# A change to a kernel

A Trainium2 kernel in raw Bass. Each change is traced through the code before it is run; then its result is given, and at the end why.

## The inputs

From the reference program:

~~~python
D_MODEL = 1024
BATCH = 1
SEQ = 512
DEPTH = 2
DEC_BATCH = 8
DEC_SEQ = 8
PAST_LEN = 512
PAGE_SIZE = 128
HEAD_DIM = 64
ML_HEADS = 4
RW_HEADS = 4
NSA_HEADS = 8
NSA_KV_HEADS = 2
NSA_GROUP = NSA_HEADS // NSA_KV_HEADS
ML_WIDTH = ML_HEADS * HEAD_DIM
RW_WIDTH = RW_HEADS * HEAD_DIM
NSA_WIDTH = NSA_HEADS * HEAD_DIM
KV_WIDTH = NSA_KV_HEADS * HEAD_DIM
MIX_WIDTH = ML_WIDTH + RW_WIDTH + NSA_WIDTH
ML_CHUNK = 64
ML_CONV = 4
ML_NORM_EPS = 1e-6
RW_LORA_W = 64
RW_LORA_A = 64
RW_LORA_G = 128
RW_GN_EPS = 64e-5
CMP_LEN = 32
CMP_STRIDE = 16
CMP_HID = 128
SEL_BLOCK = 64
SEL_TOPN = 8
WINDOW = 512
Q_BLOCK = 64
ROPE_THETA = 10000.0
D_FF = 2816
N_EXPERTS = 8
TOP_K = 2
D_EXP = 1408
RMS_EPS = 1e-6
NEG = -1e30
SEL_NEG = -1e9
FORCE_BONUS = 1e3
ML_COLS = 4 * ML_WIDTH + 2 * ML_HEADS
RW_COLS = 3 * RW_WIDTH + RW_LORA_W + RW_LORA_A + RW_LORA_G
NSA_COLS = NSA_WIDTH + 6 * KV_WIDTH + 3 * NSA_HEADS
N_IN = ML_COLS + RW_COLS + NSA_COLS
~~~

The reference program's inputs, by name, type and shape:

~~~text
x_prompt: float32 [1, 512, 1024]
x_sample: float32 [8, 8, 1024]
cache_nsa_kv: float32 [2, 40, 128, 4, 2, 64]
cache_win_kv: float32 [2, 8, 512, 2, 2, 64]
state_mlstm_C: float32 [2, 8, 4, 64, 64]
state_mlstm_n: float32 [2, 8, 4, 64]
state_mlstm_m: float32 [2, 8, 4]
state_mlstm_conv: float32 [2, 8, 3, 512]
state_rwkv_S: float32 [2, 8, 4, 64, 64]
state_rwkv_shift: float32 [2, 8, 1024]
page_table: int32 [8, 4]
norm_mix_w: float32 [2, 1024]
w_in: float32 [2, 1024, 3360]
ml_conv_w: float32 [2, 4, 512]
ml_conv_b: float32 [2, 512]
ml_b_i: float32 [2, 4]
ml_b_f: float32 [2, 4]
ml_norm_w: float32 [2, 256]
rw_mu: float32 [2, 1024]
rw_w0: float32 [2, 256]
rw_w2: float32 [2, 64, 256]
rw_a0: float32 [2, 256]
rw_a2: float32 [2, 64, 256]
rw_g2: float32 [2, 128, 256]
rw_k_k: float32 [2, 256]
rw_k_a: float32 [2, 256]
rw_r_k: float32 [2, 4, 64]
rw_ln_w: float32 [2, 256]
rw_ln_b: float32 [2, 256]
nsa_cmp_pos: float32 [2, 2, 32, 64]
nsa_cmp_w1: float32 [2, 2, 2048, 128]
nsa_cmp_w2: float32 [2, 2, 128, 64]
w_out: float32 [2, 1024, 1024]
norm_ffn_w: float32 [2, 1024]
ffn_w1: float32 [1, 1024, 2816]
ffn_w3: float32 [1, 1024, 2816]
ffn_w2: float32 [1, 2816, 1024]
moe_router: float32 [1, 1024, 8]
moe_w1: float32 [1, 8, 1024, 1408]
moe_w3: float32 [1, 8, 1024, 1408]
moe_w2: float32 [1, 8, 1408, 1024]
norm_final_w: float32 [1024]
~~~

## The kernel

This version passes the check below. Parts that the changes do not touch are left out, as marked.

~~~python
from contextlib import ExitStack
import numpy as np
import concourse.bass as bass
from concourse import mybir
F32 = mybir.dt.float32
F32R = mybir.dt.float32r
I32 = mybir.dt.int32
ALU = mybir.AluOpType
ACT = mybir.ActivationFunctionType
AX = mybir.AxisListType
P = 128
D = 1024
KD = D // P
SEQ = 512
NB = 8
TS = 8
NS_TOK = NB * TS
T = SEQ + NS_TOK
HALF = T // 2
PT = SEQ // P
TILES = [(i * P, P) for i in range(PT)] + [(SEQ, NS_TOK)]
# ... lines 22 to 25 left out
CMP = 31
# ... lines 27 to 29 left out
FC = 11
# ... lines 31 to 33 left out
CR, CWA, CRK, CRV, CG = 8, 10, 11, 13, 15
CNQ, CCK, CCV, CSK, CSV, CWK, CWV, CGATE = 16, 20, 21, 22, 23, 24, 25, 26
NCH = 27
# ... lines 37 to 45 left out
def tables():
    c = {}
    i = np.arange(P)
    c["ident"] = np.eye(P)
    c["ones"] = np.ones((P, P))
    c["onesbd"] = (i[:, None] // HD == i[None, :] // HD) * 1.0
# ... lines 52 to 60 left out
    ang = (pos[None, :] * inv[:, None]).astype(np.float32)
    c["cos"] = np.tile(np.cos(ang), (4, 1))
    c["sin"] = np.tile(np.sin(ang), (4, 1))
    up = i[:, None] <= i[None, :]
    seg = i[:, None] // TS == i[None, :] // TS
    c["tri"] = np.where(i[None, :] <= i[:, None], 0.0, NEG)
    c["mlp"] = np.where(up, 0.0, NEG)
    c["mls"] = np.where(up & seg, 0.0, NEG)
    st = i[:, None] < i[None, :]
    c["rwp"] = np.concatenate([st, up], 1) * 1.0
    c["rws"] = np.concatenate([(st & seg)[:, :64], (up & seg)[:, :64]], 1) * 1.0
# ... lines 72 to 79 stand in the diff
    c["bd65"] = np.tile((i[:, None] // HD == b65[None, :]) * 1.0, (1, 2))
    t64 = np.arange(64)
    c["segbt"] = np.tile((np.arange(NB)[:, None] == t64[None, :] // TS).reshape(1, -1), (P, 1)) * 1.0
    c["segsb"] = (i[:, None] // TS == np.arange(NB)[None, :]) * 1.0
    cm = (np.arange(CMP) * STRIDE + CLEN - 1)[None, None, :] <= (np.arange(PT)[None, :, None] * P + i[:, None, None])
    c["cm1"] = cm.reshape(P, -1) * 1.0
    c["cma"] = np.where(cm, 0.0, NEG).reshape(P, -1)
    r = i
    rb, rt = r // 32, r % TS
    col = np.arange(64)
    new = [((col[None, :] // TS == rb[:, None] + 4 * q) & (col[None, :] % TS <= rt[:, None])) for q in range(2)]
# ... lines 91 to 99 left out
    for j in range(2):
# ... lines 101 to 103 left out
        c[f"pair{j}"] = s
# ... lines 105 to 119 left out
class Chain:
    def __init__(self, eng, sem):
        self.eng, self.sem, self.n = eng, sem, 0
    def __call__(self, ins, *signals):
# ... lines 124 to 126 left out
        for s in signals:
            self.eng.sem_inc(s, 1)
class Space:
    def __init__(self, buf, start, end):
        self.buf, self.at, self.end = buf, start, end
    def take(self, *dims):
        n = int(np.prod(dims))
        assert self.at + n <= self.end, (self.at, n, self.end)
        v = self.buf[:, self.at:self.at + n]
        self.at += n
        if len(dims) == 2:
            v = v.rearrange("p (a b) -> p a b", b=dims[1])
        elif len(dims) == 3:
            v = v.rearrange("p (a b c) -> p a b c", b=dims[1], c=dims[2])
        elif len(dims) == 4:
            v = v.rearrange("p (a b c d) -> p a b c d", b=dims[1], c=dims[2], d=dims[3])
        return v
def build(nc, A):
    with ExitStack() as ctx:
# ... lines 146 to 150 left out
        def S(name):
            if name not in sems:
                part = name.startswith(FIRST)
                if part or name.startswith(SECOND):
                    if used[part] == len(shared):
                        shared.append(ctx.enter_context(nc.semaphore(f"part_{len(shared)}")))
                    sems[name] = shared[used[part]]
                    used[part] += 1
                else:
                    sems[name] = ctx.enter_context(nc.semaphore(name))
            return sems[name]
        def sb(name, cols):
            return ctx.enter_context(nc.sbuf_tensor(name, [P, cols], F32))
        ARENA = 21000
# ... lines 165 to 174 left out
        cols_buf = put_at("cols_buf", NCH * T, place["cols"])
# ... lines 176 to 187 left out
        ps_buf = ctx.enter_context(nc.psum_tensor("ps_buf", [P, 8, 512], F32))
        def tb(name, rows=None, lo=0):
            c, r, w = TAB[name]
            return tab[lo:(rows or r), c:c + w]
        ident = tb("ident")
# ... lines 193 to 198 left out
        cols = cols_buf[:, :].rearrange("p (k t) -> p k t", t=T)
        HB = h_buf[:, :].rearrange("p (m i c) -> p m i c", m=2, i=5)
# ... lines 201 to 212 left out
        prod = sm.take(2, 12)
# ... lines 214 to 222 left out
        ups = sm.take(2, 4)
        def V(name, k=0, lo=0, hi=P):
            c = VEC[name] + k
            return vec[lo:hi, c:c + 1]
        def bank(i, n=512, rows=P):
# ... lines 228 to 232 left out
        squares = cols_buf[:, 0:KD * T].rearrange("p (k t) -> p k t", t=T)
# ... lines 234 to 256 left out
        sp3 = Space(arena, 0, ARENA)
        rw_w = sp3.take(2, 256)
        ra = sp3.take(2, T)
        rg = sp3.take(2, T)
        rcum = sp3.take(2, T)
        rcumx = sp3.take(2, T)
        rkk = sp3.take(2, T)
        rk2 = sp3.take(2, T)
        KR = sp3.take(2, 2 * T)
        nbt = sp3.take(2, T)
        kht = sp3.take(2, T)
        e3 = sp3.take(2, T)
        tk_flat = sp3.take(5 * 3 * 256)
        TK = tk_flat.rearrange("p (i c) -> p i c", i=5)
# ... lines 271 to 285 stand in the diff
        def kr(j, i, which, n, lo=0, hi=P):
            o = 2 * TILES[i][0] + which * n
            return KR[lo:hi, j, o:o + n]
        sp4 = Space(arena, 0, ARENA)
        ckb = sp4.take(9, 2, 512)
        cw1 = sp4.take(CLEN, P)
        hid = sp4.take(4, 9 * CMP)
        ckT = sp4.take(9 * CMP)
        cvt = sp4.take(9, 2, HD)
        cw2 = sp4.take(2, HD)
# ... lines 296 to 308 left out
        qrot = Space(cols_buf, 0, 4 * T).take(4, T)
# ... lines 310 to 316 left out
        htmp = Space(cols_buf, 2 * FC * T, NCH * T).take(2, T)
        def raw(slot, nk):
            return arena[:, slot * UNIT:slot * UNIT + nk * P]
        def part(slot, which, nk, size=UNIT):
            a = (2 * slot + which) * size
            return whl_buf[:, a:a + nk * P]
        def split_hi(a, slot, rslot, nk, size, *sig):
            a(nc.scalar.copy(part(slot, 0, nk, size), raw(rslot, nk)), *sig)
        def split_lo(g, slot, rslot, nk, size, *sig):
            g(nc.gpsimd.tensor_tensor(part(slot, 1, nk, size), raw(rslot, nk), part(slot, 0, nk, size).bitcast(F32),
                                      ALU.subtract), *sig)
# ... lines 328 to 336 left out
        def unit_products(slot, nk, size, xh, xl, b, before=None):
            wh = part(slot, 0, nk, size).rearrange("p (k c) -> p k c", c=P)
            wl = part(slot, 1, nk, size).rearrange("p (k c) -> p k c", c=P)
            for k in range(nk):
                if before:
                    before(k)
                for n_, (w, m) in enumerate(((wh, xh), (wh, xl), (wl, xh))):
                    f_, l_ = k == 0 and n_ == 0, k == nk - 1 and n_ == 2
                    last = wide(b, w[:, k, :], m[:, k, :], f_, l_)
# ... lines 346 to 361 left out
        def norm_pe(tag):
            for k in range(KD):
                nc.tensor.wait_ge(S(tag + "_squares"), k + 1)
                last = wide(0, tb("ones"), squares[:, k, :], k == 0, k == KD - 1)
            last.then_inc(S(tag + "_sum"), 1)
        def norm_dve(v, tag, rs, w, final=False):
            ve = nc.vector
            ve.wait_ge(S(tag + "_sum"), 1)
            v(ve.tensor_scalar(halves(rs), two(0), 1.0 / D, 1e-6, ALU.mult, ALU.add), S(tag + "_mean"))
            ve.wait_ge(S(tag + "_root"), 1)
            v(ve.reciprocal(rs, rs))
            for k in range(KD + 1):
                if k < KD:
                    dst = hmix[:, k, :] if final else ntmp[:, k % 3, :]
                    v(ve.scalar_tensor_tensor(dst, x[:, k, :], w(k), rs, ALU.mult, ALU.mult),
# ... lines 377 to 429 left out
        def proj_dve(v):
# ... lines 431 to 439 left out
            def both(c):
# ... lines 441 to 519 left out
        def ml_pe():
# ... lines 521 to 534 left out
            for i, (t0, n) in enumerate(TILES):
                mask = tb("mlp" if n == P else "mls", n)[:, 0:n]
# ... lines 537 to 583 left out
        def ml_act(a):
            ac = nc.scalar
            for i, (t0, n) in enumerate(TILES):
# ... lines 587 to 592 left out
                ac.sem_inc(S("ml_D"), 1)
                if i < 4:
                    ac.wait_ge(S("ml_h"), i + 1)
        def ml_dve(v):
# ... lines 597 to 615 left out
            for i, (t0, n) in enumerate(TILES):
# ... lines 617 to 634 left out
                v(ve.tensor_tensor(HB[0:n, 0, i, :].rearrange("p (h d) -> p h d", h=4), num[:, :, 0:HD],
                                   den[0:n, 4:8].unsqueeze(2).to_broadcast([n, 4, HD]), ALU.mult))
                if i < 4:
# ... lines 638 to 642 left out
                    v(ve.tensor_tensor(Cp, Cp, tb("bd65"), ALU.mult), S("ml_state"), S("ml_h"))
                else:
                    for j in range(2):
                        v(ve.tensor_tensor(vm[0:64], v1[0:64, 4, 130 * j:130 * j + 130].unsqueeze(1).to_broadcast([64, NB, 130]),
                                           tb("segsb", 64).unsqueeze(2).to_broadcast([64, NB, 130]), ALU.mult), S("ml_vm"))
                        ve.wait_ge(S("ml_add"), 5 + j)
                        v(ve.tensor_tensor(Cs[:, j], Cs[:, j], decb[:, j, 4:12].unsqueeze(2).to_broadcast([P, NB, 130]), ALU.mult))
# ... lines 650 to 653 left out
                    ve.sem_inc(S("ml_final"), 1)
        def rwprep_pe():
# ... lines 656 to 670 left out
            for j in range(2):
                last = wide(4 + 2 * j, tb("onesbd"), e3[:, j, :])
            last.then_inc(S("rw_kk_sum"), 1)
            pe.wait_ge(S("rw_rk"), 1)
            for j in range(2):
                last = wide(2 * j, tb("onesbd"), Yb2[:, j, :])
            last.then_inc(S("rw_rk_sum"), 1)
            pe.wait_ge(S("rw_ready"), 1)
            for i, (t0, n) in enumerate(TILES):
                if i:
                    pe.wait_ge(S("rw_rows_out"), i)
                for j in range(2):
                    pe.transpose(ps_buf[0:n, 6, P * j:P * j + P], nbt[:, j, t0:t0 + n], ident)
                    pe.transpose(ps_buf[0:n, 6, 256 + P * j:256 + P * j + P], kht[:, j, t0:t0 + n], ident)
                    last = pe.transpose(ps_buf[0:n, 7, P * j:P * j + P], cols[:, CRV + j, t0:t0 + n], ident)
                last.then_inc(S("rw_rows"), 1)
        def rwprep_act(a):
# ... lines 688 to 701 left out
            ac.sem_inc(S("rw_g_out"), 1)
# ... lines 703 to 707 left out
            ac.sem_inc(S("rw_kk_len"), 1)
# ... lines 709 to 714 left out
        def rwprep_dve(v):
# ... lines 716 to 727 left out
            v(ve.tensor_tensor(nbt, rkk, e3, ALU.mult))
            for j in range(2):
                v(ve.scalar_tensor_tensor(Yb2[:, j, :], cols[:, CR + j, :], V("rk", j), rk2[:, j, :], ALU.mult, ALU.mult))
            v(ve.tensor_scalar(kht, rcumx, -float(np.exp(-0.5)), None, ALU.mult))
            ve.wait_ge(S("rw_g_out"), 1)
            ve.sem_inc(S("rw_rk"), 1)
            for j in range(2):
                v(ve.tensor_tensor_scan(rcum[:, j, :], tb("reset"), kht[:, j, :], 0.0, ALU.mult, ALU.add))
            v(ve.tensor_tensor(rcumx, rcum, kht, ALU.subtract))
            for j in range(2):
                v(ve.tensor_copy(mid[:, j, :], rcum[:, j, P // 2 - 1:SEQ:P]))
            for buf in (rcum, rcumx):
                for j in range(2):
                    w = buf[:, j, 0:SEQ].rearrange("p (c t) -> p c t", t=P)
                    v(ve.tensor_tensor(w, w, mid[:, j, :].unsqueeze(2).to_broadcast([P, PT, P]), ALU.subtract))
            ve.sem_inc(S("rw_cum"), 1)
            ve.wait_ge(S("rw_rk_sum"), 1)
            ve.wait_ge(S("rw_e3"), 1)
            def krv(j, which):
                yield KR[:, j, 0:2 * SEQ].rearrange("p (i w t) -> p i w t", w=2, t=P)[:, :, which, :], 0, SEQ
                yield KR[:, j, 2 * SEQ + which * 64:2 * SEQ + which * 64 + 64].rearrange("p (i t) -> p i t", i=1), SEQ, T
            for j in range(2):
                for dst, a0, b0 in krv(j, 0):
                    n = min(P, b0 - a0)
                    v(ve.tensor_tensor(dst, nbt[:, j, a0:b0].rearrange("p (i t) -> p i t", t=n),
                                       rcumx[:, j, a0:b0].rearrange("p (i t) -> p i t", t=n), ALU.mult))
                v(ve.tensor_tensor(halves(rcumx[:, j, :]), halves(cols[:, CRV + j, :]), two(2 * j), ALU.mult))
            v(ve.scalar_tensor_tensor(nbt, nbt, -1.0, ra, ALU.mult, ALU.mult))
            v(ve.tensor_tensor(nbt, nbt, e3, ALU.mult))
            v(ve.tensor_tensor(kht, rk2, e3, ALU.mult))
            ve.wait_ge(S("rw_e2"), 1)
            for j in range(2):
                for dst, a0, b0 in krv(j, 1):
                    n = min(P, b0 - a0)
                    v(ve.tensor_tensor(dst, cols[:, CR + j, a0:b0].rearrange("p (i t) -> p i t", t=n),
                                       rcum[:, j, a0:b0].rearrange("p (i t) -> p i t", t=n), ALU.mult))
                v(ve.tensor_copy(prod[:, j, 0:4], rcum[:, j, P - 1:SEQ:P]))
                v(ve.tensor_copy(prod[:, j, 4:12], rcum[:, j, SEQ + TS - 1:T:TS]))
            v(ve.tensor_copy(ups, prod[:, :, 0:4]))
            v(ve.tensor_tensor(ups[:, :, 0:3], ups[:, :, 0:3], midp[:, :, 1:4], ALU.mult), S("rw_ready"))
            for i, (t0, n) in enumerate(TILES):
                ve.wait_ge(S("rw_rows"), i + 1)
                v(ve.tensor_copy(TK[0:n, i, 0:512], ps_buf[0:n, 6, 0:512]))
# ... lines 771 to 934 stand in the diff
            v(ve.tensor_reduce(n64, hb, AX.X, ALU.add))
            v(ve.tensor_scalar(n64, n64, 1.0 / HD, None, ALU.mult))
            v(ve.tensor_tensor(hb, hb, n64.unsqueeze(2).to_broadcast([P, 40, HD]), ALU.subtract))
            v(ve.tensor_tensor(hsq, hb, hb, ALU.mult))
            v(ve.tensor_reduce(n64b, hsq, AX.X, ALU.add))
            v(ve.tensor_scalar(n64b[:, 0:20], n64b[:, 0:20], 1.0 / HD, 1e-6, ALU.mult, ALU.add))
            v(ve.tensor_scalar(n64b[:, 20:40], n64b[:, 20:40], 1.0 / HD, 64e-5, ALU.mult, ALU.add), S("hn_var"))
            ve.wait_ge(S("hn_root"), 1)
            v(ve.reciprocal(n64b, n64b))
            v(ve.tensor_tensor(hb, hb, n64b.unsqueeze(2).to_broadcast([P, 40, HD]), ALU.mult), S("hn_done"))
# ... lines 945 to 959 left out
        def hn_pe():
            pe = nc.tensor
            pe.wait_ge(S("hn_done"), 1)
            for m in range(2):
                for j in range(2):
                    for i, (t0, n) in enumerate(TILES):
                        b = 2 * (2 * m + j)
                        o = ps_buf[:, b, t0:t0 + n] if i < 4 else ps_buf[:, b + 1, 0:n]
                        last = pe.transpose(o, HB[0:n, m, i, P * j:P * j + P], ident[0:n, 0:n])
                    last.then_inc(S("hn_T"), 1)
        ROPED = [(CNQ, 0), (CNQ + 1, 1), (CNQ + 2, 2), (CNQ + 3, 3), (CSK, None), (CWK, None)]
        def cmp_pe():
            pe = nc.tensor
            for r_, (c, _) in enumerate(ROPED):
                if r_ >= 2:
                    pe.wait_ge(S("rope_out"), r_ - 1)
                b = 2 * (r_ % 2)
                wide(b, tb("rot"), cols[:, c, :]).then_inc(S("rope_rot"), 1)
            pe.wait_ge(S("rope_out"), 6)
            for w, c in enumerate((CSV, CWV)):
                for i, (t0, n) in enumerate(TILES):
                    o = ps_buf[0:n, 2 * w, i * P:i * P + P] if i < 4 else ps_buf[0:n, 2 * w + 1, 0:P]
                    last = pe.transpose(o, cols[:, c, t0:t0 + n], ident)
            last.then_inc(S("at_vrows"), 1)
            pe.wait_ge(S("at_gspread"), 4)
            for q in range(2):
                last = pe.matmul(ps_buf[:, 4, 24 * q:24 * q + 24], rtmp[64:88, P * q:P * q + P], ident[64:88, 64:88], start=True, stop=True)
# ... lines 987 to 989 left out
            for j in range(2):
# ... lines 991 to 994 left out
                for g in range(2):
                    lo = 64 * g
                    u = 2 * j + g
                    for p_ in range(CLEN):
                        pe.matmul(bank(2 * u, 9 * CMP), cw1[lo:lo + 64, p_, :],
                                  ckb[lo:lo + 64, :, j, p_:p_ + STRIDE * (CMP - 1) + 1:STRIDE],
                                  start=p_ == 0, stop=p_ == CLEN - 1)
                        last = pe.matmul(bank(2 * u + 1, 1), cw1[lo:lo + 64, p_, :],
                                         vec[lo:lo + 64, VEC["cpos"] + 32 * j + p_:VEC["cpos"] + 32 * j + p_ + 1],
# ... lines 1004 to 1007 left out
            for g in range(2):
                pe.matmul(ps_buf[64 * g:64 * g + 64, g, 0:9 * CMP], cw2[:, 0, :], hid[:, g, :], start=True, stop=True)
                for s_ in range(9):
                    o = ps_buf[0:CMP, 2 + 2 * g, 64 * s_:64 * s_ + 64] if s_ < 8 else ps_buf[0:CMP, 3 + 2 * g, 0:64]
                    last = pe.matmul(o, hid[:, 2 + g, CMP * s_:CMP * s_ + CMP], cw2[:, 1, :], start=True, stop=True)
# ... lines 1013 to 1019 left out
        def cmp_dve(v):
            ve = nc.vector
            for r_, (c, q) in enumerate(ROPED):
                ve.wait_ge(S("rope_rot"), r_ + 1)
                b = 2 * (r_ % 2)
                dst = cols[:, c, :] if q is None else qrot[:, q, :]
                v(ve.tensor_tensor(halves(rtmp), two(b), halves(tb("sin")), ALU.mult))
                v(ve.tensor_tensor(dst, cols[:, c, :], tb("cos"), ALU.mult))
                v(ve.tensor_tensor(dst, dst, rtmp, ALU.add), S("rope_out"))
# ... lines 1029 to 1034 left out
            for w, src in ((0, None), (1, qrot)):
                for i in range(4):
                    s_ = cols[:, CNQ + i, SEQ:T] if src is None else qrot[:, i, SEQ:T]
                    dst = qrs[:, w, :].rearrange("p (b i t) -> p b i t", i=4, t=TS)[:, :, i, :]
                    v(ve.tensor_copy(dst, s_.rearrange("p (b t) -> p b t", t=TS)))
            ve.wait_ge(S("at_vrows"), 1)
            for w, dst in enumerate((svt, wvt)):
                v(ve.tensor_copy(dst[:, 0:4, :], bank(2 * w).rearrange("p (i c) -> p i c", i=4)))
                v(ve.tensor_copy(dst[0:64, 4, :], ps_buf[0:64, 2 * w + 1, 0:P]))
            ve.wait_ge(S("at_gates"), 1)
            for q in range(2):
                v(ve.tensor_tensor(sg24, ps_buf[:, 4, 24 * q:24 * q + 24], tb("rowi"), ALU.mult))
# ... lines 1047 to 1061 left out
        def at_pe():
            pe = nc.tensor
            def scores(u):
                i, h, g, br = UNITS[u]
                lo, t0, n = 64 * g, P * i, width(u)
                if u >= 2:
                    pe.wait_ge(S("at_exp"), u - 1)
                q = (cols[lo:lo + 64, CNQ + h, t0:t0 + P] if br == 0 else qrot[lo:lo + 64, h, t0:t0 + P])
                if br == 0:
                    kk = ckT[lo:lo + 64, 8 * CMP:9 * CMP]
                    mask = tb("cma")[:, CMP * i:CMP * i + CMP]
                else:
                    kk = cols[lo:lo + 64, CSK if br == 1 else CWK, 0:n]
                    mask = tb("tri")
                pe.matmul(bank(u % 2, n), q, kk, start=True, stop=False)
                m = mask.shape[1]
                pe.matmul(ps_buf[:, u % 2, n - m:n], ident, mask, start=False, stop=True).then_inc(S("at_scores"), 1)
# ... lines 1079 to 1134 left out
        def at_dve(v):
            ve = nc.vector
            for s_ in range(NU + 2):
# ... lines 1138 to 1143 left out
                if 1 <= s_ <= NU:
# ... lines 1145 to 1153 left out
                    else:
                        ve.sem_inc(S("at_ready"), 1)
# ... lines 1156 to 1172 left out
        def sa_pe():
            pe = nc.tensor
            for u, (q, g) in enumerate(SU):
                lo = 64 * g
# ... lines 1177 to 1188 left out
                pe.transpose(ps_buf[0:CMP, 2, 0:P], Sb[:, 0, 0:CMP], ident).then_inc(S("sa_T"), 1)
# ... lines 1190 to 1193 left out
                pe.matmul(bank(5, 9), PTb[0:CMP, 0, 0, :], tb("ov"), start=True, stop=True).then_inc(S("sa_pv"), 1)
                pe.wait_ge(S("sa_imp1"), u + 1)
                pe.matmul(bank(5, 9), tb("same"), impz, start=True, stop=True).then_inc(S("sa_imp"), 1)
                for br in (1, 2):
# ... lines 1198 to 1208 left out
                    pe.transpose(ps_buf[0:64, 3, 0:P], Sb[:, 0, SEQ:T], ident).then_inc(S("sa_T"), 1)
                    pe.wait_ge(S("sa_PT"), 3 * u + br + 1)
                    for b in range(4):
                        o = ps_buf[32 * b:32 * b + 32, 4, 0:64]
                        r_ = slice(32 * b, 32 * b + 32)
# ... lines 1214 to 1221 left out
        def sa_act(a):
            ac = nc.scalar
            for u in range(4):
                for br in range(3):
                    n = CMP if br == 0 else T
                    ac.wait_ge(S("sa_max"), 3 * u + br + 1)
                    src = bank(0, CMP) if br == 0 else Sb[:, 0, :]
# ... lines 1229 to 1236 left out
        def sa_dve(v):
# ... lines 1238 to 1240 left out
            for u, (q, g) in enumerate(SU):
                for br in range(3):
                    ve.wait_ge(S("sa_scores"), 3 * u + br + 1)
                    if br == 0:
                        src = bank(0, CMP)
                    else:
                        src = Sb[:, 0, :]
# ... lines 1248 to 1265 left out
                    if br == 0:
# ... lines 1267 to 1275 left out
                        ve.sem_inc(S("sa_acc"), 1)
# ... lines 1277 to 1382 left out
        def ex_sp(e):
            for u in range(NUN):
                sync.wait_ge(S("g_raw_free"), e * NUN + (u + 1))
                src = A["w13"][e * 2 * FC + u] if u < 2 * FC else A["w2"][e * KD + (u - 2 * FC)]
                sync.dma_start(raw(u % 3, nk_of(u)), src).then_inc(S(f"g_raw_in_{u % 3}"), 16)
# ... lines 1388 to 1402 left out
        def ex_pe(e):
            pe = nc.tensor
            for u in range(NUN):
                pe.wait_ge(S("g_w_ready"), e * NUN + (u + 1))
                if u < 2 * FC:
# ... lines 1408 to 1414 left out
                    if u == 1:
                        pe.wait_ge(S("g_gate_row"), e + 1)
                        wide(6, tb("ones")[0:8, :], cTe[0:8, :]).then_inc(S("g_gate"), 1)
# ... lines 1418 to 1444 left out
        def iteration_ends(eng, tag):
            eng.drain().then_inc(S(tag + "_arrived"), 1)
            eng.wait_ge(S(tag + "_go"), 1)
            eng.sem_inc(S(tag + "_left"), 1)
        def clear(tag):
# ... lines 1450 to 1463 left out
            sync.sem_inc(S(tag + "_go"), 1)
# ... lines 1465 to 1469 left out
        with nc.Block() as block:
            @block.vector
            def _(eng):
# ... lines 1473 to 1476 left out
                eng.sem_inc(S("g_out_free"), FREE_OUT)
                eng.sem_inc(S("g_h"), 2)
# ... lines 1479 to 1552 left out
            def _(eng):
                eng.wait_ge(S("g_in"), 80)
                eng.sem_inc(S("g_unit_done"), FREE_PARTS)
# ... lines 1556 to 1581 left out
            def _(eng):
# ... lines 1583 to 1587 left out
                eng.sem_inc(S("g_raw_free"), FREE_RAW)
                with eng.Fori(0, DEPTH) as l:
                    one = lambda name, k: A[name][bass.ds(k, 1)]
                    def ld(dst, name, k, sem):
                        eng.dma_start(dst, A[name][k]).then_inc(S(sem), 16)
# ... lines 1593 to 1614 left out
                    eng.wait_ge(S("rw_final"), 1)
                    eng.dma_start(A["o_Sp"][l], S0).then_inc(S("rw_outs"), 16)
                    eng.dma_start(A["o_Ss"][l], S0s.rearrange("p j b c -> p (j b c)")).then_inc(S("rw_outs"), 16)
# ... lines 1618 to 1790 left out
def kernel(**inputs):
# ... lines 1792 to 1795 left out
    A = {}
    for name, a in arrays.items():
        A[name] = nc.dram_tensor("d_" + name, a.shape, mybir.dt.from_np(a.dtype), kind="ExternalInput").ap()
    for name, shape in OUTS.items():
        A[name] = nc.dram_tensor("d_" + name, shape, F32, kind="ExternalOutput").ap()
# ... lines 1801 to 1803 left out
~~~

## The check

Each version is built for the chip and then run in the instruction-level simulator with its race detector on. The run must end, and the outputs must be finite and agree with the reference within bounds. A version can fail by a data race, a semaphore race, a deadlock, NaN or inf, wrong values, a read of memory that it has not written, or a refusal by the build. The simulator fills memory that was never written with NaN and refuses most reads of bytes that still belong to an earlier tile.

## Change 1, to the kernel above

~~~diff
--- before.py
+++ after.py
@@ -72,8 +72,9 @@
     lev = []
     for k in range(7):
         b = 1 << k
-        lev.append((i[:, None] // (2 * b) == i[None, :] // (2 * b)) & (i[:, None] // b % 2 == 0)
-                   & (i[None, :] // b % 2 == 1))
+        m = ((i[:, None] // (2 * b) == i[None, :] // (2 * b)) & (i[:, None] // b % 2 == 0)
+             & (i[None, :] // b % 2 == 1))
+        lev.append(m.T if k else m)
     c["lev"] = np.concatenate(lev, 1) * 1.0
     c["bd"] = np.tile(c["onesbd"], (1, 2))
     b65 = np.repeat(np.arange(2), 65)
@@ -271,15 +272,15 @@
         XU = sp3.take(2, 256)
         S0 = sp3.take(256)
         mid = sp3.take(2, 4)
-        M1 = cols_buf[:, 0:1024].rearrange("p (h c) -> p h c", h=4)
-        M2 = cols_buf[:, 1024:2048].rearrange("p (h c) -> p h c", h=4)
-        Dm = cols_buf[:, 2048:2560]
-        Dt = cols_buf[:, 2560:3072]
+        RW_AT = (0, CR * T)
+        M1 = [cols_buf[:, c:c + 1024].rearrange("p (h c) -> p h c", h=4) for c in RW_AT]
+        M2 = [cols_buf[:, c + 1024:c + 2048].rearrange("p (h c) -> p h c", h=4) for c in RW_AT]
+        Dm = [cols_buf[:, c + 2048:c + 2560] for c in RW_AT]
+        Dt = [cols_buf[:, c + 2560:c + 3072] for c in RW_AT]
         S0s = sp3.take(2, NB, P)
-        Nb = sp3.take(512)
-        Yb = sp3.take(512)
+        rmask = sp3.take(NB, 64)
+        Yb = [sp3.take(512), cols_buf[:, RW_AT[1] + 3072:RW_AT[1] + 3584]]
         kmask = cols_buf[:, 2048:2560].rearrange("p (b t) -> p b t", b=NB)
-        rmask = Nb.rearrange("p (b t) -> p b t", b=NB)
         umask = cols_buf[:, 0:1024].rearrange("p (b c) -> p b c", b=NB)
         vmask = cols_buf[:, 1024:2048].rearrange("p (b c) -> p b c", b=NB)
         hsq = tk_flat[:, 0:2560].rearrange("p (g d) -> p g d", d=HD)
@@ -771,164 +772,201 @@
                 v(ve.tensor_copy(TK[0:n, i, 512:768], ps_buf[0:n, 7, 0:256]), S("rw_rows_out"))
         def levels(i):
             return 7 if i < 4 else 3
+        RW_GROUPS = [(0, 1), (2, 3), (4,)]
         def rw_pe():
             pe = nc.tensor
-            lv, rounds = 0, 0
-            for i, (t0, n) in enumerate(TILES):
-                if i:
-                    pe.wait_ge(S("rw_tile"), i)
-                for h in range(4):
-                    j, f = h // 2, h % 2
-                    lo, hi = 64 * f, 64 * f + 64
-                    both = KR[lo:hi, j, 2 * t0:2 * t0 + 2 * n]
-                    pe.matmul(ps_buf[0:n, f, j * 2 * n:(j + 1) * 2 * n], nbt[lo:hi, j, t0:t0 + n], both, start=True, stop=True)
-                    last = pe.matmul(ps_buf[0:n, 2 + f, j * 2 * n:(j + 1) * 2 * n], kht[lo:hi, j, t0:t0 + n], both,
-                                     start=True, stop=True)
-                last.then_inc(S("rw_prods"), 1)
-                pe.wait_ge(S("rw_D1"), i + 1)
-                for q in range(4):
-                    last = pe.transpose(ps_buf[0:n, 4, q * n:q * n + n], Dt[0:n, q * n:q * n + n], ident[0:n, 0:n])
-                last.then_inc(S("rw_D1T"), 1)
-                for k in range(1, levels(i)):
-                    lv += 1
-                    pe.wait_ge(S("rw_N"), lv)
+            rounds = [0, 0]
+            for group in RW_GROUPS:
+                for s_, i in enumerate(group):
+                    t0, n = TILES[i]
+                    if i and s_:
+                        pe.wait_ge(S("rw_tile"), group[0])
+                    for b, m, sig in ((0, nbt, "rw_prods"), (2, kht, "rw_prods2")):
+                        for h in range(4):
+                            j, f = h // 2, h % 2
+                            lo, hi = 64 * f, 64 * f + 64
+                            last = pe.matmul(ps_buf[0:n, 4 * s_ + b + f, j * 2 * n:(j + 1) * 2 * n], m[lo:hi, j, t0:t0 + n],
+                                             KR[lo:hi, j, 2 * t0:2 * t0 + 2 * n], start=True, stop=True)
+                        last.then_inc(S(sig), 1)
+                for s_, i in enumerate(group):
+                    n = TILES[i][1]
+                    pe.wait_ge(S("rw_D1"), i + 1)
                     for q in range(4):
-                        last = pe.matmul(ps_buf[0:n, 5, q * n:q * n + n], Nb[0:n, q * n:q * n + n], Dm[0:n, q * n:q * n + n],
-                                         start=True, stop=True)
-                    last.then_inc(S("rw_Y"), 1)
-                    pe.wait_ge(S("rw_Y_out"), lv)
-                    for q in range(4):
-                        s_ = slice(q * n, q * n + n)
-                        if k < levels(i) - 1:
-                            pe.matmul(ps_buf[0:n, 6, s_], Dt[0:n, s_], Yb[0:n, s_], start=True, stop=True)
-                        last = pe.matmul(ps_buf[0:n, 7, s_], Yb[0:n, s_], Dt[0:n, s_], start=True, stop=True)
-                    last.then_inc(S("rw_DD"), 1)
-                pe.wait_ge(S("rw_inv"), i + 1)
+                        last = pe.transpose(ps_buf[0:n, 4 * s_, q * n:q * n + n], Dt[s_][0:n, q * n:q * n + n], ident[0:n, 0:n])
+                    last.then_inc(S("rw_D1T"), 1)
+                n, L = TILES[group[0]][1], levels(group[0])
+                for k in range(1, L):
+                    for s_ in range(len(group)):
+                        rounds[s_] += 1
+                        pe.wait_ge(S(f"rw_level_{s_}"), rounds[s_])
+                        for q in range(4):
+                            last = pe.matmul(ps_buf[0:n, 4 * s_, q * n:q * n + n], M1[s_][0:n, q, 0:n],
+                                             Dm[s_][0:n, q * n:q * n + n], start=True, stop=True)
+                        last.then_inc(S(f"rw_Y_{s_}"), 1)
+                    for s_ in range(len(group)):
+                        pe.wait_ge(S(f"rw_Y_out_{s_}"), rounds[s_])
+                        for b, l_, r_ in ((1, Dt, Yb), (2, Yb, Dt)):
+                            if b == 2 or k < L - 1:
+                                for q in range(4):
+                                    c = slice(q * n, q * n + n)
+                                    last = pe.matmul(ps_buf[0:n, 4 * s_ + b, c], l_[s_][0:n, c], r_[s_][0:n, c],
+                                                     start=True, stop=True)
+                        last.then_inc(S(f"rw_DD_{s_}"), 1)
+                for s_, i in enumerate(group):
+                    rw_tile_pe(i, s_)
+        def rw_tile_pe(i, s_):
+            pe = nc.tensor
+            t0, n = TILES[i]
+            pe.wait_ge(S("rw_inv"), i + 1)
+            if i < 4:
+                pe.wait_ge(S("rw_state"), i + 1)
+            else:
+                pe.wait_ge(S("rw_state_in"), 16)
+            for j in range(2):
+                o = ps_buf[0:n, 3, P * j:P * j + P]
                 if i < 4:
-                    pe.wait_ge(S("rw_state"), i + 1)
+                    pe.matmul(o, kr(j, i, 0, n), S0[:, P * j:P * j + P], start=True, stop=False)
                 else:
-                    pe.wait_ge(S("rw_state_in"), 16)
+                    pe.wait_ge(S("rw_kmask"), j + 1)
+                    for b in range(NB):
+                        last = pe.matmul(o, kmask[:, b, :], S0s[:, j, b, :], start=b == 0, stop=False)
+                    last.then_inc(S("rw_kmask_used"), 1)
+                for f in range(2):
+                    c = P * j + 64 * f
+                    last = pe.matmul(ps_buf[0:n, 3, c:c + 64], M2[s_][0:n, 2 * f + j, 0:n], TK[0:n, i, 512 + c:512 + c + 64],
+                                     start=False, stop=f == 1)
+            last.then_inc(S("rw_X"), 1)
+            pe.wait_ge(S("rw_X_out"), i + 1)
+            for h in range(4):
+                q = (h % 2) * 2 + h // 2
+                last = pe.matmul(ps_buf[0:n, 3, 256 + 64 * h:256 + 64 * h + 64], Dt[s_][0:n, q * n:q * n + n],
+                                 XU[0:n, 0, 64 * h:64 * h + 64], start=True, stop=True)
+            last.then_inc(S("rw_U"), 1)
+            pe.wait_ge(S("rw_U_out"), i + 1)
+            if i < 4:
                 for j in range(2):
-                    o = ps_buf[0:n, 4, P * j:P * j + P]
-                    if i < 4:
-                        pe.matmul(o, kr(j, i, 0, n), S0[:, P * j:P * j + P], start=True, stop=False)
-                    else:
-                        pe.wait_ge(S("rw_kmask"), j + 1)
-                        for b in range(NB):
-                            last = pe.matmul(o, kmask[:, b, :], S0s[:, j, b, :], start=b == 0, stop=False)
-                        last.then_inc(S("rw_kmask_used"), 1)
-                    for f in range(2):
-                        c = P * j + 64 * f
-                        last = pe.matmul(ps_buf[0:n, 4, c:c + 64], M2[0:n, 2 * f + j, 0:n], TK[0:n, i, 512 + c:512 + c + 64],
-                                         start=False, stop=f == 1)
-                last.then_inc(S("rw_X"), 1)
-                pe.wait_ge(S("rw_X_out"), i + 1)
-                for h in range(4):
-                    q = (h % 2) * 2 + h // 2
-                    last = pe.matmul(ps_buf[0:n, 5, 64 * h:64 * h + 64], Dt[0:n, q * n:q * n + n],
-                                     XU[0:n, 0, 64 * h:64 * h + 64], start=True, stop=True)
-                last.then_inc(S("rw_U"), 1)
-                pe.wait_ge(S("rw_U_out"), i + 1)
+                    o = ps_buf[:, 7, 256 + P * j:256 + P * j + P]
+                    pe.matmul(o, TK[0:n, i, P * j:P * j + P], XU[0:n, 1, P * j:P * j + P], start=True, stop=False)
+                    pe.matmul(o, TK[0:n, i, 256 + P * j:256 + P * j + P], TK[0:n, i, 512 + P * j:512 + P * j + P],
+                              start=False, stop=True)
+            for j in range(2):
+                o = ps_buf[0:n, 7, P * j:P * j + P]
+                if i < 4:
+                    pe.matmul(o, kr(j, i, 1, n), S0[:, P * j:P * j + P], start=True, stop=False)
+                else:
+                    pe.wait_ge(S("rw_rmask"), j + 1)
+                    for b in range(NB):
+                        last = pe.matmul(o, rmask[:, b, :], S0s[:, j, b, :], start=b == 0, stop=False)
+                    last.then_inc(S("rw_rmask_used"), 1)
+                for f in range(2):
+                    c = P * j + 64 * f
+                    pe.matmul(ps_buf[0:n, 7, c:c + 64], M1[s_][0:n, 2 * f + j, n:2 * n], XU[0:n, 1, c:c + 64],
+                              start=False, stop=False)
+                    last = pe.matmul(ps_buf[0:n, 7, c:c + 64], M2[s_][0:n, 2 * f + j, n:2 * n],
+                                     TK[0:n, i, 512 + c:512 + c + 64], start=False, stop=f == 1)
+            last.then_inc(S("rw_y"), 1)
+            if i == 4:
                 for j in range(2):
-                    o = ps_buf[0:n, 6, P * j:P * j + P]
-                    if i < 4:
-                        pe.matmul(o, kr(j, i, 1, n), S0[:, P * j:P * j + P], start=True, stop=False)
-                    else:
-                        pe.wait_ge(S("rw_rmask"), j + 1)
-                        for b in range(NB):
-                            last = pe.matmul(o, rmask[:, b, :], S0s[:, j, b, :], start=b == 0, stop=False)
-                        last.then_inc(S("rw_rmask_used"), 1)
-                    for f in range(2):
-                        c = P * j + 64 * f
-                        pe.matmul(ps_buf[0:n, 6, c:c + 64], M1[0:n, 2 * f + j, n:2 * n], XU[0:n, 1, c:c + 64],
-                                  start=False, stop=False)
-                        last = pe.matmul(ps_buf[0:n, 6, c:c + 64], M2[0:n, 2 * f + j, n:2 * n],
-                                         TK[0:n, i, 512 + c:512 + c + 64], start=False, stop=f == 1)
-                last.then_inc(S("rw_y"), 1)
-                if i < 4:
-                    for j in range(2):
-                        o = ps_buf[:, 7, P * j:P * j + P]
-                        pe.matmul(o, TK[0:n, i, P * j:P * j + P], XU[0:n, 1, P * j:P * j + P], start=True, stop=False)
-                        last = pe.matmul(o, TK[0:n, i, 256 + P * j:256 + P * j + P], TK[0:n, i, 512 + P * j:512 + P * j + P],
+                    pe.wait_ge(S("rw_umask"), j + 1)
+                    for g in range(2):
+                        o = ps_buf[:, 2 * j + g, 0:512]
+                        pe.matmul(o, TK[0:n, i, P * j:P * j + P], umask[0:n, 4 * g:4 * g + 4, :], start=True, stop=False)
+                        last = pe.matmul(o, TK[0:n, i, 256 + P * j:256 + P * j + P], vmask[0:n, 4 * g:4 * g + 4, :],
                                          start=False, stop=True)
                     last.then_inc(S("rw_add"), 1)
-                else:
-                    for j in range(2):
-                        pe.wait_ge(S("rw_umask"), j + 1)
-                        for g in range(2):
-                            o = ps_buf[:, 2 * j + g, 0:512]
-                            pe.matmul(o, TK[0:n, i, P * j:P * j + P], umask[0:n, 4 * g:4 * g + 4, :], start=True, stop=False)
-                            last = pe.matmul(o, TK[0:n, i, 256 + P * j:256 + P * j + P], vmask[0:n, 4 * g:4 * g + 4, :],
-                                             start=False, stop=True)
-                        last.then_inc(S("rw_add"), 1)
         def rw_dve(v):
             ve = nc.vector
             v(ve.memset(S0, 0.0), S("rw_state"))
-            done = 0
-            for i, (t0, n) in enumerate(TILES):
+            rounds = [0, 0]
+            for group in RW_GROUPS:
+                n, L = TILES[group[0]][1], levels(group[0])
                 mask = tb("rwp" if n == P else "rws", n)[:, 0:2 * n].unsqueeze(1).to_broadcast([n, 2, 2 * n])
-                ve.wait_ge(S("rw_prods"), i + 1)
-                for f in range(2):
-                    for M, b in ((M1, f), (M2, 2 + f)):
-                        v(ve.tensor_tensor(M[0:n, 2 * f:2 * f + 2, 0:2 * n],
-                                           ps_buf[0:n, b, 0:4 * n].rearrange("p (j c) -> p j c", j=2), mask, ALU.mult))
                 def lev(k):
                     return tb("lev", n)[:, P * k:P * k + n].unsqueeze(1).to_broadcast([n, 4, n])
                 def q4(b):
                     return b[0:n, 0:4 * n].rearrange("p (q c) -> p q c", q=4)
-                v(ve.tensor_tensor(q4(Dt), M1[0:n, :, 0:n], lev(0), ALU.mult))
-                v(ve.tensor_tensor(q4(Dt), q4(Dt), ident[0:n, 0:n].unsqueeze(1).to_broadcast([n, 4, n]), ALU.add), S("rw_D1"))
-                ve.wait_ge(S("rw_D1T"), i + 1)
-                v(ve.tensor_copy(Dm[0:n, 0:4 * n], ps_buf[0:n, 4, 0:4 * n]))
-                for k in range(1, levels(i)):
-                    done += 1
-                    v(ve.tensor_tensor(q4(Nb), M1[0:n, :, 0:n], lev(k), ALU.mult), S("rw_N"))
-                    ve.wait_ge(S("rw_Y"), done)
-                    v(ve.tensor_copy(Yb[0:n, 0:4 * n], ps_buf[0:n, 5, 0:4 * n]), S("rw_Y_out"))
-                    ve.wait_ge(S("rw_DD"), done)
-                    v(ve.tensor_tensor(Dt[0:n, 0:4 * n], Dt[0:n, 0:4 * n], ps_buf[0:n, 7, 0:4 * n], ALU.add))
-                    if k < levels(i) - 1:
-                        v(ve.tensor_tensor(Dm[0:n, 0:4 * n], Dm[0:n, 0:4 * n], ps_buf[0:n, 6, 0:4 * n], ALU.add))
+                def masked(M, s_, b):
+                    for f in range(2):
+                        v(ve.tensor_tensor(M[s_][0:n, 2 * f:2 * f + 2, 0:2 * n],
+                                           ps_buf[0:n, 4 * s_ + b + f, 0:4 * n].rearrange("p (j c) -> p j c", j=2), mask, ALU.mult))
+                for s_, i in enumerate(group):
+                    ve.wait_ge(S("rw_prods"), i + 1)
+                    masked(M1, s_, 0)
+                    v(ve.tensor_tensor(q4(Dt[s_]), M1[s_][0:n, :, 0:n], lev(0), ALU.mult))
+                    v(ve.tensor_tensor(q4(Dt[s_]), q4(Dt[s_]), ident[0:n, 0:n].unsqueeze(1).to_broadcast([n, 4, n]), ALU.add),
+                      S("rw_D1"))
+                for s_, i in enumerate(group):
+                    ve.wait_ge(S("rw_D1T"), i + 1)
+                    v(ve.tensor_copy(Dm[s_][0:n, 0:4 * n], ps_buf[0:n, 4 * s_, 0:4 * n]), S(f"rw_level_{s_}"))
+                    ve.wait_ge(S("rw_prods2"), i + 1)
+                    masked(M2, s_, 2)
+                def keep(s_):
+                    rounds[s_] += 1
+                    ve.wait_ge(S(f"rw_Y_{s_}"), rounds[s_])
+                    v(ve.tensor_tensor(q4(Yb[s_]), q4(ps_buf[:, 4 * s_, :]), lev(k), ALU.mult), S(f"rw_Y_out_{s_}"))
+                def grow(b, D, s_, *sig):
+                    v(ve.tensor_tensor(D[s_][0:n, 0:4 * n], D[s_][0:n, 0:4 * n], ps_buf[0:n, 4 * s_ + b, 0:4 * n], ALU.add), *sig)
+                pair = len(group) == 2
+                for k in range(1, L):
+                    keep(0)
+                    if pair:
+                        if k > 1:
+                            grow(2, Dt, 1)
+                        keep(1)
+                    ve.wait_ge(S("rw_DD_0"), rounds[0])
+                    if k < L - 1:
+                        grow(1, Dm, 0, S("rw_level_0"))
+                    grow(2, Dt, 0)
+                    if pair:
+                        ve.wait_ge(S("rw_DD_1"), rounds[1])
+                        if k < L - 1:
+                            grow(1, Dm, 1, S("rw_level_1"))
                 ve.sem_inc(S("rw_inv"), 1)
-                def spread(dst, j, which, sig):
-                    v(ve.tensor_tensor(dst, kr(j, 4, which, 64).unsqueeze(1).to_broadcast([P, NB, 64]),
-                                       tb("segbt").rearrange("p (b t) -> p b t", b=NB), ALU.mult), S(sig))
-                if i == 4:
-                    spread(kmask, 0, 0, "rw_kmask")
-                    spread(rmask, 0, 1, "rw_rmask")
-                    ve.wait_ge(S("rw_kmask_used"), 1)
-                    spread(kmask, 1, 0, "rw_kmask")
-                ve.wait_ge(S("rw_X"), i + 1)
-                v(ve.tensor_copy(XU[0:n, 0, :], ps_buf[0:n, 4, 0:256]), S("rw_X_out"))
-                ve.wait_ge(S("rw_U"), i + 1)
-                v(ve.tensor_copy(XU[0:n, 1, :], ps_buf[0:n, 5, 0:256]), S("rw_U_out"))
-                if i == 4:
-                    ve.wait_ge(S("rw_rmask_used"), 1)
-                    spread(rmask, 1, 1, "rw_rmask")
-                ve.wait_ge(S("rw_y"), i + 1)
-                v(ve.tensor_copy(HB[0:n, 1, i, :], ps_buf[0:n, 6, 0:256]))
-                if i < 4:
-                    ve.wait_ge(S("rw_add"), i + 1)
-                    v(ve.tensor_tensor(S0, S0, ps_buf[:, 7, 0:256], ALU.add))
-                    for j in range(2):
-                        w = S0[:, P * j:P * j + P]
-                        v(ve.scalar_tensor_tensor(w, w, ups[:, j, i:i + 1], tb("onesbd"), ALU.mult, ALU.mult),
-                          *([S("rw_state"), S("rw_tile")] if j else []))
-                else:
-                    for j in range(2):
-                        if j:
-                            ve.wait_ge(S("rw_add"), 5)
-                        for m, src in ((umask, XU[0:64, 1, P * j:P * j + P]), (vmask, TK[0:64, 4, 512 + P * j:512 + P * j + P])):
-                            v(ve.tensor_tensor(m[0:64], src.unsqueeze(1).to_broadcast([64, NB, P]),
-                                               tb("segsb", 64).unsqueeze(2).to_broadcast([64, NB, P]), ALU.mult))
-                        ve.sem_inc(S("rw_umask"), 1)
-                    ve.wait_ge(S("rw_add"), 6)
-                    for j in range(2):
-                        for g in range(2):
-                            w = S0s[:, j, 4 * g:4 * g + 4, :]
-                            v(ve.tensor_tensor(w, w, ps_buf[:, 2 * j + g, 0:512].rearrange("p (b c) -> p b c", b=4), ALU.add))
-                        v(ve.tensor_tensor(S0s[:, j], S0s[:, j], prod[:, j, 4:12].unsqueeze(2).to_broadcast([P, NB, P]), ALU.mult))
-                    ve.sem_inc(S("rw_final"), 1)
+                if pair:
+                    grow(2, Dt, 1, S("rw_inv"))
+                for i in group:
+                    rw_tile_dve(v, i)
+        def rw_tile_dve(v, i):
+            ve = nc.vector
+            t0, n = TILES[i]
+            def spread(dst, j, which, sig):
+                v(ve.tensor_tensor(dst, kr(j, 4, which, 64).unsqueeze(1).to_broadcast([P, NB, 64]),
+                                   tb("segbt").rearrange("p (b t) -> p b t", b=NB), ALU.mult), S(sig))
+            if i == 4:
+                spread(kmask, 0, 0, "rw_kmask")
+                spread(rmask, 0, 1, "rw_rmask")
+                ve.wait_ge(S("rw_kmask_used"), 1)
+                spread(kmask, 1, 0, "rw_kmask")
+            ve.wait_ge(S("rw_X"), i + 1)
+            v(ve.tensor_copy(XU[0:n, 0, :], ps_buf[0:n, 3, 0:256]), S("rw_X_out"))
+            ve.wait_ge(S("rw_U"), i + 1)
+            v(ve.tensor_copy(XU[0:n, 1, :], ps_buf[0:n, 3, 256:512]), S("rw_U_out"))
+            if i == 4:
+                ve.wait_ge(S("rw_rmask_used"), 1)
+                spread(rmask, 1, 1, "rw_rmask")
+            ve.wait_ge(S("rw_y"), i + 1)
+            if i < 4:
+                v(ve.tensor_tensor(S0, S0, ps_buf[:, 7, 256:512], ALU.add))
+                for j in range(2):
+                    w = S0[:, P * j:P * j + P]
+                    v(ve.scalar_tensor_tensor(w, w, ups[:, j, i:i + 1], tb("onesbd"), ALU.mult, ALU.mult),
+                      *([S("rw_state")] if j else []))
+            v(ve.tensor_copy(HB[0:n, 1, i, :], ps_buf[0:n, 7, 0:256]), S("rw_tile"))
+            if i == 4:
+                for j in range(2):
+                    if j:
+                        ve.wait_ge(S("rw_add"), 1)
+                    for m, src in ((umask, XU[0:64, 1, P * j:P * j + P]), (vmask, TK[0:64, 4, 512 + P * j:512 + P * j + P])):
+                        v(ve.tensor_tensor(m[0:64], src.unsqueeze(1).to_broadcast([64, NB, P]),
+                                           tb("segsb", 64).unsqueeze(2).to_broadcast([64, NB, P]), ALU.mult))
+                    ve.sem_inc(S("rw_umask"), 1)
+                ve.wait_ge(S("rw_add"), 2)
+                for j in range(2):
+                    for g in range(2):
+                        w = S0s[:, j, 4 * g:4 * g + 4, :]
+                        v(ve.tensor_tensor(w, w, ps_buf[:, 2 * j + g, 0:512].rearrange("p (b c) -> p b c", b=4), ALU.add))
+                    v(ve.tensor_tensor(S0s[:, j], S0s[:, j], prod[:, j, 4:12].unsqueeze(2).to_broadcast([P, NB, P]), ALU.mult))
+                ve.sem_inc(S("rw_final"), 1)
         def hn_dve(v):
             ve = nc.vector
             hb = h_buf[:, :].rearrange("p (g d) -> p g d", d=HD)
~~~

### Trace

1. Hunks in order.
 - Tables: `lev` blocks for k = 1..6 are transposed; k = 0 is kept.
 - Buffers: `M1`, `M2`, `Dm`, `Dt`, `Yb` become pairs. Set 0 starts at column 0 of `cols_buf`, set 1 at CR*T. `Nb` goes and `rmask` gets its own space.
 - `rw_pe`: tiles run as (0,1), (2,3), (4,). Slot s_ uses PSUM banks 4*s_ to 4*s_+3. New semaphores are `rw_prods2`, `rw_level_s`, `rw_Y_s`, `rw_Y_out_s` and `rw_DD_s`.
 - `rw_tile_pe`: X and U are in bank 3, y and the state sum in bank 7.
 - `rw_dve` and `rw_tile_dve`: matching order. `rw_add` now counts only tile 4, and `rw_tile` is signalled by the `HB` copy.

2. Masks. Before, Y = (M1*lev)^T Dm; now Y = (M1^T Dm)*lev^T. Is that equal? At level k, Dm is block diagonal with blocks of b. An entry in an odd row block and even column block therefore sums only over the even block of M1^T, which is what the masked product kept. `lev(0)` multiplies M1 itself and stays untransposed. Both forms give one value.

3. Space. `Nb` took 512 columns and `rmask` takes 8*64 = 512. One 512-column `Yb` stays in the arena and the other lies in `cols_buf`. The arena total does not change. T = 512 + 64 = 576, so set 1 runs from 8*576 = 4608 to 4608 + 3584 = 8192. Set 0 ends at 3072, so they are disjoint. The N queries start at 16*576 = 9216, so set 1 stays clear of them.

4. Does set 1 overwrite inputs still needed? It covers chunks 8 to 14 in part, including r and v. The last printed v reads are `pe.transpose(... cols[:, CRV + j, t0:t0 + n], ident)`. The vector queue waits for `rw_rows` at 5 before it leaves `rwprep_dve`, and writes M1[1] only later. The r products are earlier on the same vector queue. Nothing printed reads chunks 8 to 14 afterwards.

5. Level counts. For a pair, L = 7. `rw_level_0` gets one increment from the `Dm` copy and five from k = 1..5, so six; PE waits 1..6. The second pair brings 7..12. Tile 4 has L = 3: one plus one gives 13 and 14, and PE's rounds reach 14. Slot 1 stops at 12 on both sides. `rw_Y_s` and `rw_DD_s` match round by round.

6. First level, slot 0. D1T goes to bank 0 after `rw_D1` at 1, which follows the M1 reads. Y then overwrites bank 0 after `rw_level_0`, signalled by the copy that read D1T. DD writes banks 1 and 2. Bank 2 held the kht product, read by `masked(M2, s_, 2)`; `keep(0)` follows that on the vector queue, and PE waits for its `rw_Y_out_0`. Closed.

7. Middle level. `rw_level_0` is signalled before `grow(2, Dt, 0)` reads bank 2. Can PE overwrite bank 2 early? Its next DD waits `rw_Y_out_0`, signalled by the later `keep(0)`. For slot 1, the deferred `grow(2, Dt, 1)` precedes `keep(1)`, which gates DD_1. The deferral is ordered, and so is the last one, since `rw_inv` at 2 follows the final grow.

8. Tile tails. Tile 0 passes `rw_inv` at 1 while vector may still read bank 6; PE writes banks 3 and 7, a different pair. Bank 3's U waits `rw_X_out`; the next tile's X comes after `rw_U_out`. Bank 7 of tile 1 is written after `rw_U_out` at 2, behind the `HB` copy of tile 0 on the vector queue. The accumulation groups in bank 7 close before another opens, so a start's bit clearing loses no open sum. Tile 4 uses `rw_add` values 1 and 2, matching its two increments.

9. Group starts. Tile 2 reuses banks 0 to 3: the last read, U of tile 1, is covered by `rw_U_out` at 2. Tile 3 needs banks 4 to 7; `pe.wait_ge(S("rw_tile"), group[0])` waits for 2, the `HB` copy of tile 1. That closes for this pair.

10. The same wait for the first pair: i = 1, s_ = 1, group[0] = 0, so the wait is for `rw_tile` >= 0 and holds at once. What was last in banks 4 to 7? `rwprep_pe` ends with, for each tile, transposes into `ps_buf[0:n, 6, ...]` and `ps_buf[0:n, 7, ...]`. Before tile i it waits for `rw_rows_out` at i, so its last wait is for 4. Tile 4's transposes then write partitions 0 to 63 of banks 6 and 7 and raise `rw_rows` to 5.
 Vector then runs `v(ve.tensor_copy(TK[0:n, i, 0:512], ps_buf[0:n, 6, 0:512]))` and the copy from bank 7 that raises `rw_rows_out` to 5.

11. Does PE wait for that 5? From `rw_pe`'s start, tile 0's eight matmuls go to banks 0 to 3. Tile 1's first four go to banks 4 and 5, and its kht ones to 4*1 + 2 + f, banks 6 and 7, partitions 0 to 127. No effective wait stands among these sixteen matmuls. The first is `pe.wait_ge(S("rw_D1"), i + 1)`, after all of them. The removed code wrote only banks 0 to 3 before its `rw_D1` wait, and that signal follows the last row copies on the vector queue. So the removed order covered banks 6 and 7, and the new one does not.

12. Could anything else order it? Vector's waits on `rw_prods` order vector after PE, the wrong direction. The calls joining `rwprep_pe` to `rw_pe` are in left-out lines, and a wait there cannot be excluded; the diff adds none and the old order needed none. The Trainium skill's PSUM page says that a TensorE write and a VectorE read of one bank and quadrant are not arbitrated by the hardware and must be guarded by semaphore. Twelve matmuls ahead of the write make actual overlap unlikely in time, but time is not an order. If the write came first, TK for tile 4 would be wrong too.

13. Remaining places. `umask` and `vmask` overwrite M1[0] and M2[0] only after `rw_y`. `kmask` overwrites Dm[0] after the last DD. Both are ordered. How the shared semaphores behind `S` are cleared is left out; the printed counts agree.

14. Weighing. The level loop, the masks and the tails hold. The only unclosed access is tile 1's kht product in banks 6 and 7 against the vector copies of tile 4's transposed rows, in the first pair's start. It is missing an ordering edge on every schedule, so the race detector is expected to report it there first.

Verdict before the run: it fails with a data race (chance of passing: 13 in 100).

### Result

The version failed with a data race.

~~~text
PsumBankConflict: PSUM bank conflict (core 0): PE WRITE(ps_buf) and the earlier DVE READ(ps_buf) both use PSUM bank 6, partitions 0-31, and nothing orders them: the earlier instruction is DVE instruction #277 and engine PE is only synchronized with DVE instructions through #276.
Prior Instruction I-764 : DVE TensorCopy wait:S[part_44]>=5 out=[dt.float32@arena_55_set+16256:[[21000, 64], [1, 512]]] in=[dt.float32@ps_buf_set+3072:[[4096, 64], [1, 512]]]  update:S[dve_chain]++1
Current Instruction I-8103 :  PE Matmult out=[dt.float32@ps_buf_set+3072:[[4096, 128], [1, 256]]] in=[dt.float32@arena_55_set+7680:[[21000, 64], [1, 256]], dt.float32@arena_55_set+11008:[[21000, 64], [1, 128]]] start_tensor_calc=True stop_tensor_calc=True tile_size=(64, 128) tile_position=(0, 0) 
~~~

## Trying a fix

Steps 10 to 12 found this. Matmult I-8103 is the kht product of tile 1 in bank 6; TensorCopy I-764, DVE #277, reads tile 4's rows there. PE is synchronized only through #276, because `rw_tile` >= 0 orders nothing. The first pair needs `rw_rows_out` at 5, covering bank 7 too.

~~~diff
--- before.py
+++ after.py
@@ -781,5 +781,5 @@
                     t0, n = TILES[i]
                     if i and s_:
-                        pe.wait_ge(S("rw_tile"), group[0])
+                        pe.wait_ge(S("rw_tile" if group[0] else "rw_rows_out"), group[0] or len(TILES))
                     for b, m, sig in ((0, nbt, "rw_prods"), (2, kht, "rw_prods2")):
                         for h in range(4):
~~~

For tile 1 the wait becomes `rw_rows_out` >= 5, which follows both copies of tile 4's rows, so banks 6 and 7 are free. Vector needs only the earlier `rw_rows` at 5 to get there, so no cycle arises. Tile 3 keeps its wait for `rw_tile` at 2. The level counts and tails recount correctly. What remains is a second fault hidden by this one, in left-out lines that read the columns or signals the change reuses. Chance of passing: 87 in 100.

The patched version passed the check.

The run confirms that the wait for `rw_rows_out` at `len(TILES)` = 5 closes the reported conflict, and that no second fault shows in the check; the patched version was not run on a chip. It cures the fault. It orders slightly more than the fault asks: tile 1's products for banks 4 and 5 also wait, though only those for banks 6 and 7 need it. The pairing stays whole.

## Why change 1 failed

The deciding rule is in the message and on the Trainium skill's PSUM page: the hardware does not arbitrate a TensorE write against a VectorE read of one bank and quadrant. Before the change only banks 0 to 3 were written ahead of the first `rw_D1` wait, whose signal follows the row copies on the vector queue. A chip could raise a collision and read wrong rows if the two overlap, though twelve matmuls come first; not run.

The trace in hindsight. Steps 10 and 11 decided it and hold. The counts hold on recounting: set 1 ends at 4608 + 3584 = 8192, `rw_level_0` reaches 14 and slot 1 stops at 12. Step 12 rested on left-out lines between `rwprep_pe` and `rw_pe`; the message settles that no hidden wait there orders DVE #277. Step 13 leaves the clearing of shared semaphores unseen; the patched version shows only that the check accepts it. Step 12's timing on a chip stays open, not run.

To carry over. When a phase is moved onto further PSUM banks, find the last access to each bank by another engine before it, read or write, and an order that covers it; evaluate a computed wait threshold on the first trip, since a wait for 0 orders nothing.
